# A change to a kernel

A Trainium2 kernel in raw Bass. Each change is traced through the code before it is run; then its result is given, and at the end why.

## The inputs

From the reference program:

~~~python
D_MODEL = 1024
BATCH = 1
SEQ = 512
DEPTH = 1
HEAD_DIM = 64
N_ATTN_HEADS = 8
ATTN_WIDTH = N_ATTN_HEADS * HEAD_DIM
N_CONV_GROUPS = 8
CONV_WIDTH = D_MODEL - ATTN_WIDTH
CONV_K = 3
IN_WIDTH = 3 * ATTN_WIDTH + 3 * CONV_WIDTH
DILATED_BRANCHES = ((128, 1), (512, 4), (2048, 16))
MAX_HALF = max(w // 2 for w, _ in DILATED_BRANCHES)
Q_BLOCK = 128
N_EXPERTS = 32
TOP_K = 4
D_FF = D_MODEL
SWIGLU_ALPHA = 1.702
SWIGLU_LIMIT = 7.0
EXPERT_BLOCK = 256
RMS_EPS = 1e-5
NEG_INF = -1e30
kernel_name = "hybrid_dilated_attn_shortconv_moe_encoder"
_drawn_inputs = setup_inputs
def setup_inputs(seed: int = 0) -> dict:
    key = jax.random.key(seed)
    ks = jax.random.split(key, 16)
    f32 = jnp.float32
    def gain(k, n):
        return jnp.ones((DEPTH, n), f32) + 0.02 * jax.random.normal(k, (DEPTH, n), f32)
    return {
        "x": jax.random.normal(ks[0], (BATCH, SEQ, D_MODEL), f32),
        "mix_norm_g": gain(ks[1], D_MODEL),
        "w_in": jax.random.normal(ks[2], (DEPTH, D_MODEL, IN_WIDTH), f32) * D_MODEL ** -0.5,
        "conv_w": jax.random.normal(ks[3], (DEPTH, CONV_K, CONV_WIDTH), f32) * CONV_K ** -0.5,
        "attn_out_norm_g": gain(ks[4], ATTN_WIDTH),
        "conv_out_norm_g": gain(ks[5], CONV_WIDTH),
        "w_out": jax.random.normal(ks[6], (DEPTH, D_MODEL, D_MODEL), f32) * D_MODEL ** -0.5,
        "ffn_norm_g": gain(ks[7], D_MODEL),
        "w_router": jax.random.normal(ks[8], (DEPTH, D_MODEL, N_EXPERTS), f32) * D_MODEL ** -0.5,
        "b_router": 0.01 * jax.random.normal(ks[9], (DEPTH, N_EXPERTS), f32),
        "w_gate_up": jax.random.normal(ks[10], (DEPTH, N_EXPERTS, D_MODEL, 2 * D_FF), f32) * D_MODEL ** -0.5,
        "b_gate_up": 0.01 * jax.random.normal(ks[11], (DEPTH, N_EXPERTS, 2 * D_FF), f32),
        "w_down": jax.random.normal(ks[12], (DEPTH, N_EXPERTS, D_FF, D_MODEL), f32) * D_FF ** -0.5,
        "b_down": 0.01 * jax.random.normal(ks[13], (DEPTH, N_EXPERTS, D_MODEL), f32),
        "final_norm_g": jnp.ones((D_MODEL,), f32) + 0.02 * jax.random.normal(ks[14], (D_MODEL,), f32),
    }
def setup_inputs(seed=0):
    import zlib
    import numpy as np
    out = dict(_drawn_inputs(seed))
    spreads = {}
    factors = {'b_gate_up': 8.0, 'b_down': 8.0, 'final_norm_g': 2.873}
    for name, (base, spread) in spreads.items():
        noise = np.random.default_rng([zlib.crc32(name.encode()), seed]).standard_normal(out[name].shape)
        drawn = base * np.exp(spread * noise) if base else spread * noise
        out[name] = __import__('jax').numpy.asarray(drawn.astype(out[name].dtype))
    for name, factor in factors.items():
        out[name] = (out[name] * factor).astype(out[name].dtype)
    return out
~~~

## The kernel

This version passes the check below. Parts that the changes do not touch are left out, as marked.

~~~python
from contextlib import ExitStack
import math
import concourse.bass as bass
from concourse import mybir
P = 128
F32 = mybir.dt.float32
F32R = mybir.dt.float32r
I32 = mybir.dt.int32
U32 = mybir.dt.uint32
ALU = mybir.AluOpType
ACT = mybir.ActivationFunctionType
AX = mybir.AxisListType
SEQ, D_MODEL = 512, 1024
TT = SEQ // P
KD = D_MODEL // P
HEADS, HEAD_DIM = 8, 64
# ... lines 17 to 21 left out
D_FF = D_MODEL
EPS = 1e-5
LIMIT, ALPHA = 7.0, 1.702
CHUNK = 2048
RAW_FRONT, SPLIT_FRONT = 4, 2
RAW = 12
GU_CHUNKS = D_MODEL // P
DN_CHUNKS = D_FF // (2 * P)
JOB = GU_CHUNKS + DN_CHUNKS
IN_FLIGHT = 3
BODY = 1
TURNS = BODY * JOB // RAW
FIRST = 2
TILE = 96
# ... lines 36 to 41 stand in the diff
NONE = 65535
MASKED = -1e30
def front_chunks():
# ... lines 45 to 53 left out
def build(nc, x, mix_norm_g, w_in, conv_w, attn_out_norm_g, conv_out_norm_g, w_out, ffn_norm_g,
          w_router, b_router, w_gate_up, b_gate_up, w_down, b_down, final_norm_g, out):
    chunks = front_chunks()
    N_IN = len(chunks)
    N_FRONT = N_IN + D_MODEL // (2 * P)
    tiles_of = [TT if c[0] == "v" else 2 for c in chunks]
    first_tile = [sum(tiles_of[:i]) for i in range(N_IN + 1)]
# ... lines 61 to 63 left out
    ctx = ExitStack()
    def sb(name, shape, dt=F32):
        return ctx.enter_context(nc.sbuf_tensor(name, shape, dt))
    def sem(name):
        return ctx.enter_context(nc.semaphore(name))
    def overlay(offset, *tensors):
        with ExitStack() as c:
            if offset:
                c.enter_context(nc.sbuf_tensor(f"before_{tensors[0][0]}", [P, offset // 4], F32))
            got = [c.enter_context(nc.sbuf_tensor(n, s, d)) for n, s, d in tensors]
        return got if len(got) > 1 else got[0]
    with ctx:
        raw01 = sb("raw01", [P, RAW_FRONT, CHUNK])
        with ExitStack() as front_only:
            hi01 = front_only.enter_context(nc.sbuf_tensor("hi01", [P, SPLIT_FRONT, CHUNK], F32R))
            lo01 = front_only.enter_context(nc.sbuf_tensor("lo01", [P, SPLIT_FRONT, CHUNK], F32R))
# ... lines 80 to 100 left out
        w_r = sb("w_r", [P, KD, E])
        b_r = sb("b_r", [P, E])
        K, W = 1024, 896
        merged = overlay(0, ("merged", [P, KD, SEQ], F32))
        sq_x = overlay(0, ("sq_x", [P, D_MODEL], F32))
        xnT_hi, xnT_lo = overlay(16 * K, ("xnT_hi", [P, KD, SEQ], F32R), ("xnT_lo", [P, KD, SEQ], F32R))
        qk_hi, qk_lo = overlay(48 * K, ("qk_hi", [P, 2, 2, SEQ], F32R), ("qk_lo", [P, 2, 2, SEQ], F32R))
        v_sb = overlay(64 * K, ("v_sb", [P, TT, AW], F32))
        x_sb = overlay(64 * K, ("x_sb", [P, TT, D_MODEL], F32))
        probs, pT = overlay(80 * K, ("probs", [P, TT, SEQ], F32), ("pT", [P, 2, TT, SEQ], F32))
        diff, step4, step16, seen, seen_b, seen_c = overlay(
            80 * K, ("diff", [P, W], I32), ("step4", [P, W], I32), ("step16", [P, W], I32),
            ("seen", [P, W], F32), ("seen_b", [P, W], F32), ("seen_c", [P, W], F32))
        absd, log_m, bias_h, gb_sb, gc_sb, u_sb, z_sb, sq_sb, tap = overlay(
            104 * K, ("absd", [P, W], F32), ("log_m", [P, W], F32), ("bias_h", [P, 2, W], F32),
            ("gb_sb", [P, SEQ], F32), ("gc_sb", [P, SEQ], F32), ("u_sb", [P, 2, SEQ], F32),
            ("z_sb", [P, SEQ + 2], F32), ("sq_sb", [P, 2, SEQ], F32), ("tap", [P, SEQ], F32))
        mT_hi, mT_lo = overlay(16 * K, ("mT_hi", [P, KD, SEQ], F32R), ("mT_lo", [P, KD, SEQ], F32R))
        x1 = overlay(48 * K, ("x1", [P, TT, D_MODEL], F32))
        x1T = overlay(64 * K, ("x1T", [P, KD, SEQ], F32))
        xn = x1
        sq_x1 = overlay(126 * K, ("sq_x1", [P, D_MODEL], F32))
        pick_1, chosen_p = overlay(64 * K, ("pick_1", [P, TT, TILE], F32), ("chosen_p", [P, TT, TOPK, E], F32))
        pick, iota_n = overlay(28 * K, ("pick", [P, TT, TILE], F32), ("iota_n", [P, TILE], F32))
        empty = overlay(88 * K, ("empty", [P, ROWS // P * 4], U32))
        (logits, top_v, top_i, top_f, gexp, gsum, chosen, mask, rank, dest_f, dest, entry,
         iota_e, base_e, before, cnt_f, token, token_1) = overlay(
            92 * K, ("logits", [P, TT, E], F32), ("top_v", [P, TT, 8], F32), ("top_i", [P, TT, 8], U32),
# ... lines 129 to 133 left out
            ("token", [P, TT], F32), ("token_1", [P, TT], F32))
        raw_b = overlay(32 * K, ("raw_b", [P, 2, CHUNK], F32))
        raw_f = overlay(0, ("raw_f", [P, 2, CHUNK], F32))
# ... lines 137 to 148 stand in the diff
        params_loaded = sem("params_loaded")
        g_mix_loaded = sem("g_mix_loaded")
        front_loaded = [sem(f"front_loaded{i}") for i in range(RAW_FRONT)]
# ... lines 152 to 186 left out
        b_gu_loaded, b_dn_loaded = sem("b_gu_loaded"), sem("b_dn_loaded")
        b_gu_spread, b_dn_spread = sem("b_gu_spread"), sem("b_dn_spread")
        w_loaded = [sem(f"w_loaded{i}") for i in range(RAW)]
        w_used = sem("w_used")
        gather_list_loaded, x_gathered = sem("gather_list_loaded"), sem("x_gathered")
        x_got_cleared = sem("x_got_cleared")
# ... lines 193 to 199 stand in the diff
        sum_loaded = [sem(f"sum_loaded{t}") for t in range(TT)]
        ss_f_ready, var_f_ready, std_f_ready = sem("ss_f_ready"), sem("var_f_ready"), sem("std_f_ready")
        rstd_f_ready, out_ready, out_stored = sem("rstd_f_ready"), sem("out_ready"), sem("out_stored")
        def raw_slot(m):
            for ring in (raw01, raw_a, raw_d, raw_b, raw_e, raw_c):
                if m < ring.shape[1]:
                    return ring[:, m, :]
                m -= ring.shape[1]
        def gu_chunk(n, i):
            return i if n == 0 else n * JOB - DN_CHUNKS + i
        def dn_chunk(n, i):
            return n * JOB + 2 * GU_CHUNKS + i
        def last_dn_chunk(i):
            return FIRST * JOB - DN_CHUNKS + i
        def later(first, b, step):
            return first if isinstance(b, int) and b == 0 else b * step + first
        assert BODY * JOB == TURNS * RAW
        def expert(j):
            return j % E if isinstance(j, int) else j & (E - 1)
        def round_(j):
            return j // E if isinstance(j, int) else j >> (E.bit_length() - 1)
        def fixed(eng, value):
            return value if isinstance(value, int) else eng.snap(eng.to_reg(value))
        def job_no(eng, n, b):
            return fixed(eng, later(n, b, BODY))
        def turns_of(eng, b):
            return [fixed(eng, later(16 * (turn + 1), b, 16 * TURNS)) for turn in range(TURNS + 2)]
        def is_split(i):
            return next(c[0] for n, c in enumerate(chunks) if i < first_tile[n + 1]) == "qk"
        def conv_tile(c):
            return [t for i in range(N_IN) if chunks[i][0] == "conv" for t in range(first_tile[i], first_tile[i + 1])][c]
# ... lines 231 to 234 left out
        def first_half(ring, n):
            return ring[:, 0, :].rearrange("p (k two n) -> p k two n", k=KD, two=2)[:, :, n, :]
        def bodies(eng):
            eng.wait_ge(extra_ready, 1)
            extra = eng.value_load(extra_sb[0:1, 0:1], min_val=0, max_val=ROUNDS - 1)
            jobs = extra * E + (E - FIRST + BODY - 1)
            return eng.snap(jobs if BODY == 1 else (jobs * 171) >> 9)
        def wait_used(eng, s):
            if s < N_IN:
                eng.wait_ge(proj_ready, first_tile[s + 1])
            elif (s - N_IN) % 2 == 0:
                eng.wait_ge(mix_half_used, (s - N_IN) // 2 + 1)
            else:
                eng.wait_ge(mix_ready, 2 * TT * ((s - N_IN) // 2 + 1))
        block = ctx.enter_context(nc.Block())
        @block.sync
        def _(sp):
            for t in range(TT):
                sp.dma_start(x_sb[:, t, :], x[0, t * P:(t + 1) * P, :]).then_inc(x_loaded[t], 16)
            w_in_v = w_in[0].rearrange("(k p) n -> p k n", p=P)
            for s in range(N_FRONT):
                if s >= RAW_FRONT:
                    sp.wait_ge(front_hi, s - RAW_FRONT + 1)
                    sp.wait_ge(front_lo, s - RAW_FRONT + 1)
                slot = raw01[:, s % RAW_FRONT, :]
                for n in range(2):
                    if s < N_IN:
                        c = chunks[s][1 + n]
                        src = w_in_v[:, :, c * P:(c + 1) * P]
                        dst = slot.rearrange("p (k two n) -> p k two n", k=KD, two=2)[:, :, n, :]
                    else:
                        c = 2 * (s - N_IN) + n
                        src, dst = w_out[0, c * P:(c + 1) * P, :], slot[:, n * D_MODEL:(n + 1) * D_MODEL]
                    sp.dma_start(dst, src).then_inc(first_loaded[n] if s == 0 else front_loaded[s % RAW_FRONT], 16)
            def load_gu(e, i, m, b, turns):
                wait_slot(m, b, turns)
# ... lines 271 to 278 stand in the diff
                if m >= RAW:
                    sp.wait_ge(w_used, used)
                    return
                if m < RAW_FRONT:
                    s = N_IN + m
                    sp.wait_ge(front_hi, s + 1)
                    sp.wait_ge(front_lo, s + 1)
                elif m == RAW_FRONT:
                    sp.wait_ge(conv_ready, NC_)
                    sp.wait_ge(sq_attn_summed, NA)
                    sp.wait_ge(sq_conv_summed, NC_)
                    sp.wait_ge(scores_taken, HEADS * TT)
                elif m == RAW_FRONT + 2:
                    sp.wait_ge(lists_emptied, 16)
                elif m == RAW_FRONT + 3:
                    wait_used(sp, N_FRONT - 1)
                elif m == RAW_FRONT + 5:
                    sp.wait_ge(ss_1_ready, TT)
                elif m == RAW_FRONT + 6:
                    sp.wait_ge(router_ready, TT)
            def job(n, b=0):
                j, turns = job_no(sp, n, b), turns_of(sp, b)
                e, before_e = fixed(sp, expert(j)), fixed(sp, expert(j - 1))
                for i in range(GU_CHUNKS):
                    load_gu(e, i, gu_chunk(n, i), b, turns)
                for i in range(DN_CHUNKS):
                    load_dn(before_e, i, dn_chunk(n - 1, i), b, turns)
            for i in range(GU_CHUNKS):
                load_gu(0, i, i, 0, turns_of(sp, 0))
            job(1)
            count = bodies(sp)
            with sp.Fori(0, count) as b:
                for n in range(FIRST, FIRST + BODY):
                    job(n, b)
            turns = turns_of(sp, count)
            last_e = fixed(sp, expert(later(FIRST - 1, count, BODY)))
            for i in range(DN_CHUNKS):
                load_dn(last_e, i, last_dn_chunk(i), count, turns)
            sp.wait_ge(extra_ready, 1)
            sp.wait_ge(lists_ready, 16 * TT * TOPK)
            sp.dma_start(g_fin_row[:, :], final_norm_g.partition_broadcast(P)).then_inc(g_fin_loaded, 16)
            stored, used = (fixed(sp, later(FIRST * n, count, BODY * n)) for n in (16, JOB))
            sp.wait_ge(y_stored, stored)
            sp.wait_ge(w_used, used)
            for t in range(TT):
                sp.dma_start(raw01[:, t, 0:D_MODEL], sum_rows[t * P:(t + 1) * P, :]).then_inc(sum_loaded[t], 16)
            for t in range(TT):
                sp.wait_ge(out_ready, t + 1)
                sp.dma_start(out[0, t * P:(t + 1) * P, :], raw01[:, t, 0:D_MODEL]).then_inc(out_stored, 16)
            sp.wait_ge(out_stored, 16 * TT)
        @block.gpsimd
        def _(pool):
# ... lines 331 to 359 left out
            def bias(h):
# ... lines 361 to 363 left out
                made(pool.tensor_scalar(bias_h[:, h % 2, :], absd[:, :], -slope * HEAD_DIM ** 0.5, None, ALU.mult))
                pool.tensor_tensor(bias_h[:, h % 2, :], bias_h[:, h % 2, :], log_m[:, :], ALU.add)\
                    .then_inc(bias_ready, 1)
            bias(0)
            per_p = [(g_merge[:, 0:NA], attn_out_norm_g[0].rearrange("(k p) -> p k", p=P)),
                     (g_merge[:, NA:KD], conv_out_norm_g[0].rearrange("(k p) -> p k", p=P)),
# ... lines 370 to 373 left out
                     (g_ffn_row[:, :], ffn_norm_g[0].partition_broadcast(P)),
                     (b_r[:, :], b_router[0].partition_broadcast(P)),
# ... lines 376 to 378 left out
            def convolve(c):
                dst = merged[:, NA + c, :]
                pool.wait_ge(proj_taken, conv_tile(CONV_DONE[c]) + 1)
                made(pool.tensor_tensor(z_sb[:, 1:SEQ + 1], gc_sb[:, :], u_sb[:, c % 2, :], ALU.mult))
                made(pool.tensor_scalar(dst, z_sb[:, 0:SEQ], conv_c[:, 0, c:c + 1], None, ALU.mult))
                for i in (1, 2):
                    made(pool.tensor_scalar(tap[:, :], z_sb[:, i:SEQ + i], conv_c[:, i, c:c + 1], None, ALU.mult))
                    made(pool.tensor_tensor(dst, dst, tap[:, :], ALU.add))
                pool.tensor_tensor(dst, dst, gb_sb[:, :], ALU.mult).then_inc(conv_ready, 1)
# ... lines 388 to 393 left out
            for c in range(1, NC_):
                convolve(c)
            pool.wait_ge(scores_ready, HEADS * TT)
            for t in range(TT):
                pool.dma_start(x1[:, t, :], x[0, t * P:(t + 1) * P, :]).then_inc(x_again, 16)
            pool.wait_ge(pair_ready, NA)
            made(pool.memset(empty[:, :], NONE))
            pool.dma_start(lists.rearrange("(p r) c -> p (r c)", p=P), empty[:, :]).then_inc(lists_emptied, 16)
            pool.iota(iota_e[:, :], pattern=[[1, E]], base=0, channel_multiplier=0,
                      allow_small_or_imprecise_dtypes=True).then_inc(consts_made, 1)
            pool.iota(base_e[:, :], pattern=[[LIST, E]], base=0, channel_multiplier=0,
# ... lines 405 to 417 left out
            for t in range(2, TT):
                pool.wait_ge(xn_scaled, t + 1)
                pool.tensor_tensor(xn[:, t, :], xn[:, t, :], g_ffn_row[:, :], ALU.mult).then_inc(xn_pool_ready, 1)
            last_token = pool.to_reg(SEQ - 1)
            def list_row(j):
                return fixed(pool, expert(j) * LIST + round_(j) * TILE)
            def load_list(dst, row, done):
                pool.dma_start(dst[0:TILE, :], lists[bass.ds(row, TILE), :]).then_inc(done, 16)
            def gather(j):
                row, lists_, turned = list_row(j), fixed(pool, j * 16 - 16), fixed(pool, j * 2)
                pool.wait_ge(x_gathered, j * 16 - 16)
                load_list(gather_list, row, gather_list_loaded)
                pool.wait_ge(xn_stored, 16 * TT)
                pool.wait_ge(gather_list_loaded, lists_)
                pool.wait_ge(got_turned, turned)
                gather_rows()
            def gather_rows():
                pool.indirect_dma_start(out=x_got[0:TILE, :], out_offset=None, in_=xn_rows,
                                        in_offset=bass.IndirectOffsetOnAxis(ap=gather_list[0:TILE, 0:1], axis=0),
                                        bounds_check=last_token, oob_is_err=False).then_inc(x_gathered, 16)
            def scatter(j, after):
                pool.wait_ge(y_ready, fixed(pool, j + 1))
                then = after()
                pool.wait_ge(x1_stored, 16 * TT)
                pool.wait_ge(lists_ready, 16 * TT * TOPK)
                pool.indirect_dma_start(out=sum_rows, in_=y_out[0:TILE, :], in_offset=None,
                                        out_offset=bass.IndirectOffsetOnAxis(ap=scatter_list[0:TILE, 0:1], axis=0),
# ... lines 445 to 454 stand in the diff
                load_list(scatter_list, row, scatter_list_loaded)
            pool.wait_ge(x_got_cleared, 1)
            pool.wait_ge(xn_stored, 16 * TT)
# ... lines 458 to 461 left out
            pool.wait_ge(entry_made, 1)
            pool.wait_ge(entry_ready, 1)
            for n in range(TT * TOPK):
# ... lines 465 to 472 stand in the diff
                gather(j + 1)
                if n > 1:
# ... lines 475 to 486 stand in the diff
            with pool.Fori(0, count) as b:
                for n in range(FIRST, FIRST + BODY):
                    job(n, b)
            end = fixed(pool, later(FIRST, count, BODY))
            dn_loads = fixed(pool, later(FIRST * 16, count, BODY * 16))
            row = scatter(end - 2, lambda: list_row(end - 1))
            pool.wait_ge(b_dn_loaded, dn_loads)
            load_scatter_list(end - 1, row)
            spread_dn()
            stored = scatter(end - 1, lambda: fixed(pool, end * 16))
# ... lines 497 to 499 left out
        def _(act):
# ... lines 501 to 512 left out
            def split_front(s):
                act.wait_ge(front_loaded[s % RAW_FRONT], front_loads(s))
                if s >= SPLIT_FRONT:
                    wait_used(act, s - SPLIT_FRONT)
                act.activation(hi01[:, s % SPLIT_FRONT, :], raw01[:, s % RAW_FRONT, :], ACT.Copy)\
                   .then_inc(front_hi, 1)
# ... lines 519 to 536 left out
            for s in range(3):
                for n in range(tiles_of[s]):
                    take(s, n)
                if s < 2:
                    split_front(s + 2)
# ... lines 542 to 553 left out
            for h in range(HEADS):
# ... lines 555 to 557 left out
                split_front(s + 1)
                act.wait_ge(max_ready, h + 1)
                for t in range(TT):
                    act.activation(probs[:, t, :], probs[:, t, :], ACT.Exp, bias=neg_max[:, h * TT + t:h * TT + t + 1],
                                   scale=HEAD_DIM ** -0.5, accum_out=den[:, h * TT + t:h * TT + t + 1])\
# ... lines 563 to 570 left out
                    square_conv((h - 5) // 2)
            take(N_IN - 2, 1)
            take_pair(NA - 1)
# ... lines 574 to 587 stand in the diff
            def split_merged(k):
                if k >= NA:
                    act.wait_ge(conv_ready, k - NA + 1)
                act.activation(mT_hi[:, k, :], merged[:, k, :], ACT.Copy, scale=g_merge[:, k:k + 1])\
# ... lines 592 to 595 left out
            split_front(N_IN + 1)
            square_conv(3)
            for k in range(NA, KD):
                split_merged(k)
            act.wait_ge(var_g_ready, 1)
            act.activation(std_g, std_g, ACT.Sqrt).then_inc(std_g_ready, 1)
            act.wait_ge(probs_turned, HEADS * TT)
            load_bias_gu(0)
            load_bias_dn(0)
            split_front(N_IN + 2)
            split_front(N_IN + 3)
            def square_x1(t):
                act.wait_ge(mix_taken, TT * 2 + 2 * t + 2)
                act.dma_start(sum_rows[t * P:(t + 1) * P, :], x1[:, t, :]).then_inc(x1_stored, 16)
                if t:
                    act.wait_ge(ss_1_ready, t)
                act.activation(sq_x1[:, :], x1[:, t, :], ACT.Square, accum_out=ss_1[:, t:t + 1])\
# ... lines 613 to 631 left out
            for t in range(TT):
                act.activation(xn[:, t, :], x1[:, t, :], ACT.Copy, scale=rstd_1[:, t:t + 1]).then_inc(xn_scaled, 1)
# ... lines 634 to 641 left out
            def turned(j, dst, bank_ready, ready):
                for g in range(2):
                    act.wait_ge(bank_ready, j * 2 + (g + 1))
                    act.activation(dst[:, g * TT:(g + 1) * TT, :].rearrange("p k n -> p (k n)"), bank[6 + g][:, 0:TT * TILE],
                                   ACT.Copy).then_inc(ready, 1)
            def sigmoid(j):
# ... lines 648 to 654 stand in the diff
                act.activation(y_out[0:TILE, :], y_out[0:TILE, :], ACT.Copy,
                               scale=scatter_list[0:TILE, 1:2].bitcast(F32)).then_inc(y_ready, 1)
            turned(0, xT, got_turned, xT_ready)
            sigmoid(0)
            def job(n, b=0):
                j = job_no(act, n, b)
                load_bias_gu(j)
# ... lines 662 to 668 stand in the diff
            job(1)
            count = bodies(act)
            with act.Fori(0, count) as b:
                for n in range(FIRST, FIRST + BODY):
                    job(n, b)
# ... lines 674 to 680 stand in the diff
                act.wait_ge(sum_loaded[t], 16)
                if t:
                    act.wait_ge(ss_f_ready, t)
                act.activation(y_out[:, :], raw01[:, t, 0:D_MODEL], ACT.Square, accum_out=ss_f[:, t:t + 1])\
# ... lines 685 to 688 left out
        def _(dve):
# ... lines 690 to 701 left out
            dve.scalar_tensor_tensor(absd[:, :], absd[:, :], -1.0, absd[:, :], ALU.mult, ALU.max)\
               .then_inc(bits_ready, 1)
            for t in range(TT):
                dve.wait_ge(ss_x_ready, t + 1)
                dve.tensor_scalar(std_x[:, t:t + 1], ss_x[:, t:t + 1], 1.0 / D_MODEL, EPS, ALU.mult, ALU.add)\
# ... lines 707 to 710 left out
                dve.tensor_scalar(x_sb[:, t, :], x_sb[:, t, :], rstd_x[:, t:t + 1], None, ALU.mult)\
                   .then_inc(x_scaled, 1)
            def split_front(s):
                dve.wait_ge(front_hi, s + 1)
                dve.wait_ge(front_loaded[s % RAW_FRONT], front_loads(s))
                if s >= SPLIT_FRONT:
                    wait_used(dve, s - SPLIT_FRONT)
                dve.tensor_tensor(lo01[:, s % SPLIT_FRONT, :], raw01[:, s % RAW_FRONT, :],
                                  hi01[:, s % SPLIT_FRONT, :], ALU.subtract).then_inc(front_lo, 1)
# ... lines 720 to 726 left out
            for k in range(KD):
                dve.wait_ge(xnT_hi_ready, k + 1)
                dve.scalar_tensor_tensor(xnT_lo[:, k, :], bank[k][:, :], g_mix[:, k:k + 1], xnT_hi[:, k, :],
                                         ALU.mult, ALU.subtract).then_inc(xnT_lo_ready, 1)
# ... lines 731 to 756 left out
            for h in range(HEADS):
# ... lines 758 to 768 left out
                cols = slice(h * TT, (h + 1) * TT)
# ... lines 770 to 776 left out
                for t in range(TT):
                    dve.tensor_scalar(probs[:, t, :], probs[:, t, :], rden[:, h * TT + t:h * TT + t + 1], None,
                                      ALU.mult).then_inc(probs_ready, 1)
# ... lines 780 to 789 left out
            def split_merged(k):
                dve.wait_ge(mT_hi_ready, k + 1)
                dve.scalar_tensor_tensor(mT_lo[:, k, :], merged[:, k, :], g_merge[:, k:k + 1], mT_hi[:, k, :],
                                         ALU.mult, ALU.subtract).then_inc(mT_lo_ready, 1)
# ... lines 794 to 800 left out
            dve.tensor_reduce(ss_g, bank[7][:, 0:TT * KD].rearrange("p (t g k) -> p t g k", t=TT, g=2),
                                  AX.X, ALU.add).then_inc(sums_taken, 1)
            dve.wait_ge(sums_taken, 1)
            dve.tensor_scalar(std_g, ss_g, 1.0 / AW, EPS, ALU.mult, ALU.add).then_inc(var_g_ready, 1)
# ... lines 805 to 808 left out
            for t in range(TT):
                for n in range(2):
                    dve.wait_ge(mix_ready, 2 * t + n + 1)
                    dst = x1[:, t, n * 512:(n + 1) * 512]
                    dve.scalar_tensor_tensor(dst, bank[2 * t + n][:, :], rstd_g[:, 2 * t:2 * t + 1], dst,
                                             ALU.mult, ALU.add).then_inc(mix_taken, 1)
# ... lines 815 to 818 left out
            def add_conv(t):
                for n in range(2):
# ... lines 821 to 823 left out
                    dve.scalar_tensor_tensor(dst, bank[2 * t + n][:, :], rstd_g[:, 2 * t + 1:2 * t + 2], dst,
                                             ALU.mult, ALU.add).then_inc(mix_taken, 1)
# ... lines 826 to 838 left out
            dve.tensor_scalar(std_1, ss_1, 1.0 / D_MODEL, EPS, ALU.mult, ALU.add).then_inc(var_1_ready, 1)
# ... lines 840 to 856 left out
            def gain_xn(t):
                dve.wait_ge(xn_scaled, t + 1)
                dve.tensor_tensor(xn[:, t, :], xn[:, t, :], g_ffn_row[:, :], ALU.mult).then_inc(xn_dve_ready, 1)
# ... lines 860 to 863 left out
            did(dve.tensor_tensor(rank[:, :, :], bank[1][:, 0:TT * E].rearrange("p (t e) -> p t e", t=TT),
                                  base_e[:, :].unsqueeze(1).to_broadcast([P, TT, E]), ALU.add))
            dve.wait_ge(iota_n_made, 1)
            for t in range(TT):
                dve.tensor_scalar(pick[:, t, :], iota_n[:, :], rank[:, t, 0:1], mask[:, t, 0:1],
                                  ALU.is_equal, ALU.mult).then_inc(pick_ready, 1)
            gain_xn(1)
            dve.tensor_tensor(token_1[:, :], token[:, :], mask[:, :, 1], ALU.mult).then_inc(pick_1_ready, 1)
            for t in range(TT):
                dve.tensor_scalar(pick_1[:, t, :], iota_n[:, :], float(LIST), rank[:, t, 1:2],
                                  ALU.add, ALU.is_equal).then_inc(pick_1_ready, 1)
            for t in range(TT):
                did(dve.tensor_tensor(chosen_p[:, t, :, :], chosen[:, t, :, :],
                                      rank[:, t, :].unsqueeze(1).to_broadcast([P, TOPK, E]), ALU.mult))
            dve.wait_ge(places_1_ready, 1)
            dve.tensor_scalar(gather_list[0:TILE, 0:1], bank[4][0:TILE, 0:1], float(NONE), None, ALU.add)\
               .then_inc(list_1_ready, 1)
            did(dve.tensor_reduce(dest_f[:, :], chosen_p[:, :, :, :].rearrange("p t k e -> p (t k) e"), AX.X, ALU.add))
            did(dve.tensor_copy(dest[:, :], dest_f[:, :]))
            dve.wait_ge(gate_exp_ready, 1)
            did(dve.tensor_reduce(gsum[:, 0, :], gexp[:, :, :], AX.X, ALU.add))
            did(dve.reciprocal(gsum[:, 1, :], gsum[:, 0, :]))
            dve.wait_ge(entry_made, 1)
            for t in range(TT):
                ins = dve.tensor_scalar(entry[:, t * TOPK:(t + 1) * TOPK, 1].bitcast(F32), gexp[:, t, :],
                                        gsum[:, 1, t:t + 1], None, ALU.mult)
            ins.then_inc(entry_ready, 1)
            dve.wait_ge(counts_ready, 1)
            did(dve.tensor_reduce(cnt_f[:, 0:1], bank[5][:, 0:E], AX.X, ALU.max))
            did(dve.tensor_scalar(cnt_f[:, 1:2], cnt_f[:, 0:1], float(TILE), None, ALU.is_gt))
            for r in range(2, ROUNDS):
# ... lines 895 to 956 stand in the diff
                dve.wait_ge(ss_f_ready, t + 1)
                dve.tensor_scalar(std_f[:, t:t + 1], ss_f[:, t:t + 1], 1.0 / D_MODEL, EPS, ALU.mult, ALU.add)\
                   .then_inc(var_f_ready, 1)
# ... lines 960 to 962 left out
                row = raw01[:, t, 0:D_MODEL]
                dve.scalar_tensor_tensor(row, row, rstd_f[:, t:t + 1], g_fin_row[:, :], ALU.mult, ALU.mult)\
                   .then_inc(out_ready, 1)
        @block.tensor
        def _(pe):
# ... lines 968 to 971 left out
            for t in range(TT):
# ... lines 973 to 975 left out
                for k in range(KD):
# ... lines 977 to 979 left out
            def project(s, n, first=0, last=KD):
# ... lines 981 to 987 left out
                hi = hi01[:, s % 2, :].rearrange("p (k n) -> p k n", k=KD)
                lo = lo01[:, s % 2, :].rearrange("p (k n) -> p k n", k=KD)
                for k in range(first, last):
                    if i == 0:
                        pe.wait_ge(xnT_lo_ready, k + 1)
                    if chunks[s][0] == "v":
                        cols = slice(n * P, (n + 1) * P)
                        ins = product(bank[i % 2][:, 0:2 * P], xnT_hi[:, k, cols], xnT_lo[:, k, cols],
                                      hi[:, k, :], lo[:, k, :], k == 0, k == KD - 1)
                    else:
                        cols = slice(n * P, (n + 1) * P)
# ... lines 999 to 1073 left out
            for half in range(2):
                if half == 0:
                    pe.wait_ge(proj_taken, first_tile[N_IN])
                    pe.wait_ge(pair_taken, NA)
                for c in range(2):
# ... lines 1079 to 1083 left out
                    for t in range(TT):
                        for n in range(2):
# ... lines 1086 to 1094 left out
                            for i in range(2):
                                k, q, cols = 4 * half + 2 * c + i, slice(t * P, (t + 1) * P), \
# ... lines 1097 to 1111 left out
            for t in range(TT):
                pe.wait_ge(mask_ready, t + 1)
                ins = pe.matmul(bank[1][:, t * E:(t + 1) * E], before[:, :], mask[:, t, :], start=t == 0, stop=t == TT - 1)
                if t < TT - 1:
                    pe.matmul(bank[1][:, (t + 1) * E:TT * E], ones[:, :],
                              mask[:, t, :].unsqueeze(1).to_broadcast([P, TT - 1 - t, E]), start=False, stop=False)
# ... lines 1118 to 1123 left out
            for t in range(TT):
# ... lines 1125 to 1129 left out
                for k in range(KD):
# ... lines 1131 to 1141 left out
            def transpose_got(j):
                pe.wait_ge(x_gathered, j * 16)
                turn(x_got, got_turned)
            def turn(src, done):
                for g in range(2):
                    for k in range(TT):
                        ins = pe.transpose(bank[6 + g][:, k * TILE:(k + 1) * TILE],
# ... lines 1149 to 1167 stand in the diff
                w = raw_slot(m % RAW)
                for h in range(2):
                    k = 2 * i + h
                    first, last = k == 0, k == KD - 1
                    for r in range(GROUPS):
                        bank_, cols = bank[4 + r // 2], slice(r % 2 * QUARTER, (r % 2 + 1) * QUARTER)
                        at = h * D_MODEL + r * QUARTER
                        for c in range(GROUPS):
                            pe.matmul(bank_[c * GROUP:(c + 1) * GROUP, cols], aT[:, k, c * GROUP:(c + 1) * GROUP],
                                      w[:, at:at + QUARTER], start=first and r % 2 == 0, stop=last and r > 0)
                        at = h * D_MODEL + GROUPS * QUARTER
                        ins = pe.matmul(bank_[TILE:P, cols], aT[:, k, r * GROUP:(r + 1) * GROUP],
                                        w[:, at:at + QUARTER], start=first and r % 2 == 0, stop=last and r > 0)
                ins.then_inc(w_used, 1)
# ... lines 1182 to 1185 left out
            def job(n, b=0):
                j, turns = job_no(pe, n, b), turns_of(pe, b)
                pe.wait_ge(gu_taken, j)
                pe.wait_ge(xT_ready, j * 2 + 2)
# ... lines 1190 to 1198 stand in the diff
                for i in range(DN_CHUNKS):
                    m = dn_chunk(n - 1, i)
                    down(m, i, turns[m // RAW])
            job(1)
            count = bodies(pe)
            with pe.Fori(0, count) as b:
# ... lines 1205 to 1213 stand in the diff
_INS = ['x', 'mix_norm_g', 'w_in', 'conv_w', 'attn_out_norm_g', 'conv_out_norm_g', 'w_out', 'ffn_norm_g',
        'w_router', 'b_router', 'w_gate_up', 'b_gate_up', 'w_down', 'b_down', 'final_norm_g']
_OUTS = [((1, SEQ, D_MODEL), 'float32')]
# ... lines 1217 to 1233 left out
~~~

## The check

Each version is built for the chip and then run in the instruction-level simulator with its race detector on. The run must end, and the outputs must be finite and agree with the reference within bounds. A version can fail by a data race, a semaphore race, a deadlock, NaN or inf, wrong values, a read of memory that it has not written, or a refusal by the build. The simulator fills memory that was never written with NaN and refuses most reads of bytes that still belong to an earlier tile.

## Change 1, to the kernel above

~~~diff
--- before.py
+++ after.py
@@ -36,6 +36,7 @@
 GROUP = 32
 GROUPS = TILE // GROUP
 QUARTER = D_MODEL // 4
+COLS = P // GROUP
 ROUNDS = -(-SEQ // TILE)
 LIST = (ROUNDS + 1) * TILE
 ROWS = E * LIST
@@ -137,12 +138,16 @@
         xT, aT, x_got = overlay(16 * K, ("xT", [P, KD, TILE], F32), ("aT", [P, KD, TILE], F32),
                                 ("x_got", [P, D_MODEL], F32))
         gate_in, lin_in, sig_in = overlay(
-            48 * K, ("gate_in", [P, D_FF], F32), ("lin_in", [P, D_FF], F32), ("sig_in", [P, D_FF], F32))
+            48 * K, ("gate_in", [P, GROUPS, QUARTER], F32), ("lin_in", [P, GROUPS, QUARTER], F32),
+            ("sig_in", [P, GROUPS, QUARTER], F32))
         y_out, raw_c, raw_d = overlay(64 * K, ("y_out", [P, D_MODEL], F32), ("raw_c", [P, 2, CHUNK], F32),
                                       ("raw_d", [P, 1, CHUNK], F32))
-        b_bc, raw_a, raw_e = overlay(98 * K, ("b_bc", [P, 3 * D_FF], F32), ("raw_a", [P, 2, CHUNK], F32),
+        b_dn, b_row, b_gu, raw_a, raw_e = overlay(98 * K, ("b_dn", [P, 2 * D_FF], F32), ("b_row", [P, 2, QUARTER], F32),
+                                     ("b_gu", [P, 2, QUARTER], F32), ("raw_a", [P, 2, CHUNK], F32),
                                      ("raw_e", [P, 1, CHUNK], F32))
         g_fin_row = overlay(92 * K, ("g_fin_row", [P, D_MODEL], F32))
+        with ExitStack() as expert_banks:
+            gu_bank = expert_banks.enter_context(nc.psum_tensor("gu_bank", [P, GROUPS, 512], F32))
         bank = [ctx.enter_context(nc.psum_tensor(f"bank{i}", [P, 512], F32)) for i in range(8)]
         x_loaded = [sem(f"x_loaded{t}") for t in range(TT)]
         x_again = sem("x_again")
@@ -193,7 +198,7 @@
         got_turned, xT_ready = sem("got_turned"), sem("xT_ready")
         gu_taken, gate_clamped, lin_clamped = sem("gu_taken"), sem("gate_clamped"), sem("lin_clamped")
         sig_ready, lin_gated, act_ready = sem("sig_ready"), sem("lin_gated"), sem("act_ready")
-        act_turned, aT_ready = sem("act_turned"), sem("aT_ready")
+        aT_ready, b_row_cleared = sem("aT_ready"), sem("b_row_cleared")
         y_taken, y_ready = sem("y_taken"), sem("y_ready")
         scatter_list_loaded, y_stored = sem("scatter_list_loaded"), sem("y_stored")
         g_fin_loaded = sem("g_fin_loaded")
@@ -271,8 +276,8 @@
                 sp.dma_start(raw_slot(m % RAW), w_gate_up[0, e, i * P:(i + 1) * P, :]).then_inc(w_loaded[m % RAW], 16)
             def load_dn(e, i, m, b, turns):
                 wait_slot(m, b, turns)
-                sp.dma_start(raw_slot(m % RAW).rearrange("p (i n) -> p i n", i=2),
-                             w_down[0, e, 2 * i * P:2 * (i + 1) * P, :].rearrange("(i p) n -> p i n", p=P))\
+                sp.dma_start(raw_slot(m % RAW),
+                             w_down[0, e].rearrange("(p i h) n -> i p (h n)", p=P, i=DN_CHUNKS)[i])\
                   .then_inc(w_loaded[m % RAW], 16)
             def wait_slot(m, b, turns):
                 used = fixed(sp, later(m - (RAW - 1), b, BODY * JOB)) if m >= RAW else 0
@@ -445,10 +450,8 @@
                                         bounds_check=last_token, oob_is_err=False,
                                         compute_op=ALU.add).then_inc(y_stored, 16)
                 return then
-            def spread_gu():
-                pool.partition_broadcast(b_bc[:, 0:2 * D_FF], b_bc[0:1, 0:2 * D_FF]).then_inc(b_gu_spread, 1)
             def spread_dn():
-                pool.partition_broadcast(b_bc[:, 2 * D_FF:3 * D_FF], b_bc[0:1, 2 * D_FF:3 * D_FF]).then_inc(b_dn_spread, 1)
+                pool.partition_broadcast(b_dn[:, 0:D_FF], b_dn[0:1, 0:D_FF]).then_inc(b_dn_spread, 1)
             def load_scatter_list(j, row):
                 if not (isinstance(j, int) and j == 0):
                     pool.wait_ge(y_stored, j * 16)
@@ -465,8 +468,6 @@
                 pool.indirect_dma_start(out=lists, out_offset=bass.IndirectOffsetOnAxis(ap=dest[:, n:n + 1], axis=0),
                                         in_=entry[:, n, :], in_offset=None, bounds_check=last_place,
                                         oob_is_err=False).then_inc(lists_ready, 16)
-            pool.wait_ge(b_gu_loaded, 16)
-            spread_gu()
             pool.wait_ge(lists_ready, 16 * TT * TOPK)
             def job(n, b=0):
                 j = job_no(pool, n, b)
@@ -475,12 +476,9 @@
                     dn_loads = scatter(j - 2, lambda: fixed(pool, j * 16))
                 else:
                     dn_loads = j * 16
-                gu_loads = fixed(pool, j * 16 + 16)
                 pool.wait_ge(b_dn_loaded, dn_loads)
-                pool.wait_ge(b_gu_loaded, gu_loads)
                 row = list_row(j - 1)
                 spread_dn()
-                spread_gu()
                 load_scatter_list(j - 1, row)
             job(1)
             count = bodies(pool)
@@ -574,14 +572,17 @@
             split_front(N_IN)
             square_conv(2)
             def load_bias_gu(j):
-                if not (isinstance(j, int) and j == 0):
-                    act.wait_ge(gu_taken, j)
-                act.dma_start(b_bc[0:1, 0:2 * D_FF], b_gate_up[0, bass.ds(fixed(act, expert(j)), 1), :])\
+                if isinstance(j, int) and j == 0:
+                    act.wait_ge(b_row_cleared, 1)
+                else:
+                    act.wait_ge(b_gu_spread, j)
+                row = b_gate_up[0, bass.ds(fixed(act, expert(j)), 1), :]
+                act.dma_start(b_row[0:P:GROUP, :, :], row.rearrange("o (two q n) -> (o q) two n", two=2, q=COLS))\
                    .then_inc(b_gu_loaded, 16)
             def load_bias_dn(j):
                 if not (isinstance(j, int) and j == 0):
                     act.wait_ge(y_taken, j)
-                act.dma_start(b_bc[0:1, 2 * D_FF:3 * D_FF], b_down[0, bass.ds(fixed(act, expert(j)), 1), :])\
+                act.dma_start(b_dn[0:1, 0:D_FF], b_down[0, bass.ds(fixed(act, expert(j)), 1), :])\
                    .then_inc(b_dn_loaded, 16)
             wait_used(act, N_IN - 1)
             act.wait_ge(params_loaded, 16 * 9)
@@ -648,7 +649,7 @@
                 act.wait_ge(gate_clamped, j + 1)
                 if not (isinstance(j, int) and j == 0):
                     act.wait_ge(act_ready, j)
-                act.activation(sig_in[0:TILE, :], gate_in[0:TILE, :], ACT.Sigmoid, scale=ALPHA).then_inc(sig_ready, 1)
+                act.activation(sig_in[:, :, :], gate_in[:, :, :], ACT.Sigmoid, scale=ALPHA).then_inc(sig_ready, 1)
             def scale_y(j):
                 act.wait_ge(scatter_list_loaded, j * 16 + 16)
                 act.wait_ge(y_taken, j + 1)
@@ -662,7 +663,6 @@
                 if n > 1:
                     scale_y(j - 2)
                     load_bias_dn(j - 1)
-                turned(j - 1, aT, act_turned, aT_ready)
                 turned(j + 1, xT, got_turned, xT_ready)
                 sigmoid(j)
             turned(1, xT, got_turned, xT_ready)
@@ -674,7 +674,6 @@
             end = fixed(act, later(FIRST, count, BODY))
             scale_y(end - 2)
             load_bias_dn(end - 1)
-            turned(end - 1, aT, act_turned, aT_ready)
             scale_y(end - 1)
             act.activation(std_f[:, 0:1], ss_1[:, 0:1], ACT.Sqrt)
             for t in range(TT):
@@ -895,62 +894,75 @@
                 did(dve.scalar_tensor_tensor(cnt_f[:, 1:2], cnt_f[:, 0:1], float(r * TILE), cnt_f[:, 1:2],
                                              ALU.is_gt, ALU.add))
             dve.tensor_copy(extra_sb[:, :], cnt_f[:, 1:2]).then_inc(extra_ready, 1)
+            def spread_gu():
+                dve.stream_shuffle(b_gu[:, :, :], b_row[:, :, :], [0] * GROUP).then_inc(b_gu_spread, 1)
             def clamp(j, used):
                 dve.wait_ge(b_gu_spread, j + 1)
                 dve.wait_ge(w_used, used)
                 if isinstance(j, int) and j == 0:
                     dve.wait_ge(xn_stored, 16 * TT)
                 else:
-                    dve.wait_ge(act_turned, j * 2)
-                for n in range(2):
-                    cols = slice(n * 512, (n + 1) * 512)
-                    dve.tensor_tensor(gate_in[0:TILE, cols], bank[n][0:TILE, :], b_bc[0:TILE, cols], ALU.add)
-                dve.tensor_tensor(lin_in[0:TILE, 0:512], bank[2][0:TILE, :], b_bc[0:TILE, D_FF:D_FF + 512], ALU.add)
-                for g in range(GROUPS):
-                    ins = dve.tensor_tensor(lin_in[g * GROUP:(g + 1) * GROUP, 512:1024], bank[g][TILE:P, :],
-                                            b_bc[TILE:P, D_FF + 512:2 * D_FF], ALU.add)
-                ins.then_inc(gu_taken, 1)
+                    dve.wait_ge(aT_ready, j)
+                gate_b, lin_b = (b_gu[:, n, :].unsqueeze(1).to_broadcast([P, GROUPS, QUARTER]) for n in range(2))
+                dve.tensor_tensor(gate_in[:, :, :], gu_bank[:, :, 0:QUARTER], gate_b, ALU.add)
+                dve.tensor_tensor(lin_in[:, :, :], gu_bank[:, :, QUARTER:2 * QUARTER], lin_b, ALU.add)\
+                   .then_inc(gu_taken, 1)
                 dve.wait_ge(gu_taken, j + 1)
-                dve.tensor_scalar(gate_in[0:TILE, :], gate_in[0:TILE, :], LIMIT, None, ALU.min).then_inc(gate_clamped, 1)
-                dve.tensor_scalar(lin_in[0:TILE, :], lin_in[0:TILE, :], LIMIT, -LIMIT, ALU.min, ALU.max)\
+                dve.tensor_scalar(gate_in[:, :, :], gate_in[:, :, :], LIMIT, None, ALU.min).then_inc(gate_clamped, 1)
+                dve.tensor_scalar(lin_in[:, :, :], lin_in[:, :, :], LIMIT, -LIMIT, ALU.min, ALU.max)\
                    .then_inc(lin_clamped, 1)
             def gate(j):
                 dve.wait_ge(gate_clamped, j + 1)
                 dve.wait_ge(lin_clamped, j + 1)
-                dve.scalar_tensor_tensor(lin_in[0:TILE, :], lin_in[0:TILE, :], 1.0, gate_in[0:TILE, :],
+                dve.scalar_tensor_tensor(lin_in[:, :, :], lin_in[:, :, :], 1.0, gate_in[:, :, :],
                                          ALU.add, ALU.mult)\
                    .then_inc(lin_gated, 1)
                 dve.wait_ge(lin_gated, j + 1)
                 dve.wait_ge(sig_ready, j + 1)
-                dve.tensor_tensor(lin_in[0:TILE, :], lin_in[0:TILE, :], sig_in[0:TILE, :], ALU.mult).then_inc(act_ready, 1)
+                dve.tensor_tensor(lin_in[:, :, :], lin_in[:, :, :], sig_in[:, :, :], ALU.mult).then_inc(act_ready, 1)
+            def turn_act(j, used):
+                dve.wait_ge(act_ready, j + 1)
+                if not (isinstance(j, int) and j == 0):
+                    dve.wait_ge(w_used, used)
+                dve.transpose(aT[:, :, :].rearrange("p k (r t) -> p k r t", r=GROUPS),
+                              lin_in[:, :, :].rearrange("p r (f k) -> p k r f", k=KD)).then_inc(aT_ready, 1)
             def take_y(j, used):
                 dve.wait_ge(b_dn_spread, j + 1)
                 dve.wait_ge(w_used, used)
                 if not (isinstance(j, int) and j == 0):
                     dve.wait_ge(y_stored, j * 16)
                 places = [(bank[4], 0), (bank[4], QUARTER), (bank[5], 0)]
-                dve.tensor_tensor(y_out[0:TILE, 0:512], bank[4][0:TILE, :], b_bc[0:TILE, 2 * D_FF:2 * D_FF + 512], ALU.add)
+                dve.tensor_tensor(y_out[0:TILE, 0:512], bank[4][0:TILE, :], b_dn[0:TILE, 0:512], ALU.add)
                 dve.tensor_tensor(y_out[0:TILE, 512:768], bank[5][0:TILE, 0:QUARTER],
-                                  b_bc[0:TILE, 2 * D_FF + 512:2 * D_FF + 768], ALU.add)
+                                  b_dn[0:TILE, 512:768], ALU.add)
                 for g, (bank_, col) in enumerate(places):
                     ins = dve.tensor_tensor(y_out[g * GROUP:(g + 1) * GROUP, 768:1024], bank_[TILE:P, col:col + QUARTER],
-                                            b_bc[TILE:P, 2 * D_FF + 768:3 * D_FF], ALU.add)
+                                            b_dn[TILE:P, 768:1024], ALU.add)
                 ins.then_inc(y_taken, 1)
+            dve.memset(b_row[:, :, :], 0.0).then_inc(b_row_cleared, 1)
+            dve.wait_ge(b_gu_loaded, 16)
+            spread_gu()
             clamp(0, GU_CHUNKS)
             gate(0)
+            turn_act(0, 0)
+            dve.wait_ge(b_gu_loaded, 32)
+            spread_gu()
             def job(n, b=0):
                 j = job_no(dve, n, b)
-                if n > 1:
-                    take_y(j - 2, later(dn_chunk(n - 2, DN_CHUNKS - 1) + 1, b, BODY * JOB))
                 clamp(j, later(gu_chunk(n, GU_CHUNKS - 1) + 1, b, BODY * JOB))
                 gate(j)
+                done = fixed(dve, later(dn_chunk(n - 1, DN_CHUNKS - 1) + 1, b, BODY * JOB))
+                gu_loads = fixed(dve, j * 16 + 32)
+                turn_act(j, done)
+                dve.wait_ge(b_gu_loaded, gu_loads)
+                take_y(j - 1, done)
+                spread_gu()
             job(1)
             count = bodies(dve)
             with dve.Fori(0, count) as b:
                 for n in range(FIRST, FIRST + BODY):
                     job(n, b)
             end = fixed(dve, later(FIRST, count, BODY))
-            take_y(end - 2, later(FIRST * JOB - DN_CHUNKS, count, BODY * JOB))
             take_y(end - 1, later(FIRST * JOB, count, BODY * JOB))
             dve.wait_ge(g_fin_loaded, 16)
             for t in range(TT):
@@ -1149,19 +1161,15 @@
                                            src[0:TILE, (g * TT + k) * P:(g * TT + k + 1) * P],
                                            ident[0:TILE, 0:TILE])
                     ins.then_inc(done, 1)
-            def turn_act(j):
-                pe.wait_ge(act_ready, j + 1)
-                turn(lin_in, act_turned)
             def gate_up(m, i, loads):
                 pe.wait_ge(w_loaded[m % RAW], loads)
                 w = raw_slot(m % RAW)
                 first, last = i == 0, i == GU_CHUNKS - 1
+                w = w.rearrange("p (two q n) -> p q two n", two=2, q=COLS)
                 for r in range(GROUPS):
-                    for c in range(GROUPS):
-                        pe.matmul(bank[r][c * GROUP:(c + 1) * GROUP, :], xT[:, i, c * GROUP:(c + 1) * GROUP],
-                                  w[:, r * 512:(r + 1) * 512], start=first, stop=last)
-                    ins = pe.matmul(bank[r][TILE:P, :], xT[:, i, r * GROUP:(r + 1) * GROUP], w[:, 1536:2048],
-                                    start=first, stop=last)
+                    for c in range(COLS):
+                        ins = pe.matmul(gu_bank[c * GROUP:(c + 1) * GROUP, r, :], xT[:, i, r * GROUP:(r + 1) * GROUP],
+                                        w[:, c], start=first, stop=last)
                 ins.then_inc(w_used, 1)
             def down(m, i, loads):
                 pe.wait_ge(w_loaded[m % RAW], loads)
@@ -1190,9 +1198,7 @@
                 for i in range(GU_CHUNKS):
                     m = gu_chunk(n, i)
                     gate_up(m, i, turns[m // RAW])
-                    if i == 3:
-                        turn_act(j - 1)
-                pe.wait_ge(aT_ready, j * 2)
+                pe.wait_ge(aT_ready, j)
                 transpose_got(j + 1)
                 if n > 1:
                     pe.wait_ge(y_taken, j - 1)
@@ -1205,9 +1211,8 @@
                 for n in range(FIRST, FIRST + BODY):
                     job(n, b)
             end, turns = fixed(pe, later(FIRST, count, BODY)), turns_of(pe, count)
-            turn_act(end - 1)
             pe.wait_ge(y_taken, end - 1)
-            pe.wait_ge(aT_ready, end * 2)
+            pe.wait_ge(aT_ready, end)
             for i in range(DN_CHUNKS):
                 m = last_dn_chunk(i)
                 down(m, i, turns[m // RAW])
~~~

### Trace

1. The hunks, in order.
- Constants: `COLS = P // GROUP` = 4.
- SBUF overlays: `gate_in`, `lin_in`, `sig_in` become [P, 3, 256]. `b_bc` is split into `b_dn`, `b_row`, `b_gu` at 98K. `gu_bank` [P, 3, 512] is added in PSUM under banks 0 to 2.
- Semaphores: `act_turned` goes, `b_row_cleared` comes.
- SP: `load_dn` takes `w_down` rows in the order (p i h).
- Pool: `spread_gu` and its `b_gu_loaded` waits go; `spread_dn` works on `b_dn`.
- ACT: `load_bias_gu` writes four partitions of `b_row`, and waits `b_row_cleared` for job 0 or `b_gu_spread` later. `sigmoid` covers 128 partitions. The `turned(..., aT, act_turned, ...)` calls go.
- DVE: `spread_gu` by `stream_shuffle`, `clamp` from `gu_bank`, new `turn_act` by `transpose`, `memset` of `b_row`, and a new order within `job`.
- PE: `turn_act` goes, `gate_up` writes `gu_bank`, and the `aT_ready` counts are halved.

2. Space. `b_dn` takes 8 KiB, `b_row` 2 KiB, `b_gu` 2 KiB: 12 KiB in all, equal to the old `3 * D_FF` floats. `raw_a` therefore still starts at 110K. The three activation buffers shrink from 12 KiB to 9 KiB at 48K, below `y_out` at 64K. `gu_bank` is 3 × 2 KiB per partition, released before the eight `bank` tensors are allocated, so it lies on banks 0 to 2. No growth.

3. Is the weight and bias layout consistent? `gate_up` views `w` as [p, q, two, n], so `w[:, c]` is 2 × 256 = 512 columns: gate columns c·256 onward, then linear columns c·256 onward. The output is partitions 32c to 32c+31 of one bank, 512 fp32, exactly a bank. `b_row[0:P:GROUP]` receives (q, two, n), so partition 32q holds both bias pieces of quarter q. `stream_shuffle` with a list of 32 zeros copies lane 0 of each group of 32, giving `b_gu` the right quarter. Consistent.

4. Does the transpose match `load_dn`? `lin_in` partition 32c+t, column f·8+k holds feature 256c+8f+k. The 32×32 turn puts it at partition 32c+f, index k, token 32r+t, that is feature 8p+k with p = 32c+f. `load_dn` brings row p·8 + 2i + h for chunk i, half h, and `down` uses k = 2i+h. Features agree. VectorE's 32×32 block transpose, as the Trainium skill describes it for this engine, is what is needed here.

5. Who writes `b_row` before it is read? The shuffle reads all 128 partitions while the DMA writes only partitions 0, 32, 64, 96, so `dve.memset(b_row[:, :, :], 0.0).then_inc(b_row_cleared, 1)` must run first. The DMA for job 0 waits `act.wait_ge(b_row_cleared, 1)`, and the shuffle waits `dve.wait_ge(b_gu_loaded, 16)`. Bytes are covered. The question left is whether ACT can reach past that wait.

6. Where does ACT wait? `load_bias_gu(0)` is called directly after `act.wait_ge(probs_turned, HEADS * TT)`, and the diff does not move that call. After it, in ACT's own program order, come `load_bias_dn(0)`, `split_front(N_IN + 2)`, `split_front(N_IN + 3)`, the `square_x1` definition, and later `act.activation(xn[:, t, :], ..., scale=rstd_1[...]).then_inc(xn_scaled, 1)`. A wait in a stream holds what follows it in that stream, so none of these issues until `b_row_cleared` is 1.

7. Where does DVE clear? The only increment of the new semaphore is the `memset`, which stands after `take_y`'s definition and after `dve.tensor_copy(extra_sb[:, :], ...).then_inc(extra_ready, 1)`. Before it, in DVE order, stand the x1 loop with `dve.wait_ge(mix_ready, 2 * t + n + 1)`, the `var_1_ready` step, and `gain_xn(1)`, which executes `dve.wait_ge(xn_scaled, 2)`. Also before it stands `dve.wait_ge(gate_exp_ready, 1)`.

8. Can `xn_scaled` reach 2 without ACT passing step 6? Its printed increment is ACT's loop `for t in range(TT): act.activation(xn[:, t, :], ...)`, after `load_bias_gu(0)`. Pool's printed uses of `xn_scaled` are waits. `xn` scaling also needs `rstd_1`, which rests on `ss_1`, and `ss_1` is the accumulator of `square_x1` on ACT, again after the blocked call. So ACT waits for DVE's memset, and DVE waits for ACT's `xn_scaled`: a cycle with no data dependence on timing.

9. Is there an earlier link in the same cycle? `split_front(N_IN + 2)` on ACT makes `front_hi` reach N_IN+3. DVE's `split_front` begins `dve.wait_ge(front_hi, s + 1)`, so the low half of that chunk cannot be made either; the DVE calls for these late chunks are in left-out lines. `down`-side SP slots m < 4 also wait `front_hi` at `N_IN + m + 1`, so the weight loads into slots 2 and 3 stall too. The stall spreads to SP and DVE, and PE's second mix half lacks its operands.

10. Could a left-out line clear the semaphore sooner? `b_row_cleared` is created by this diff, and left-out parts are untouched by the changes, so its one increment is the printed memset.

11. The remaining waits, briefly. The old job-0 load carried no wait, which is why the early call worked. For job 1, ACT waits `b_gu_spread` ≥ 1, met by the first DVE shuffle before `clamp(0)`; DVE then waits `b_gu_loaded` ≥ 32, which ACT issues at `load_bias_gu(j)` in job 1. That ring would close, if job 0 were reached. `turn_act(j, done)` waits `w_used` for the down chunks of j−1, which PE runs after `aT_ready` ≥ j, given by `turn_act(j - 1)`; it closes. `take_y(j - 1, done)` on DVE waits `y_stored` ≥ 16(j−1), whose scatter in Pool's job j covers j−2; it closes as well.

12. Does anything fail before the stall? `memset`, `stream_shuffle` and `transpose` have 4-byte SBUF operands on VectorE; `gate_b` is a stride-0 SBUF broadcast beside one PSUM input, within the rule of at most one PSUM tensor input. `b_row` steps partitions through dim 0 only. Matmul outputs stay in one bank each. No refusal follows from the printed rules; whether the builder accepts the 4-D transpose pattern is not stated by the Trainium skill. No new access executes before ACT blocks, so no race on the new buffers precedes it.

13. Weighing. The layouts, sizes and per-job semaphore counts agree. The wait placed inside `load_bias_gu(0)` is certain to block on every schedule, since DVE's clear lies behind `gain_xn(1)`, which needs work ACT does only after that wait. The forecast is a deadlock in the run, with a build refusal of the transpose pattern as the small remainder.

Verdict before the run: it deadlocks (chance of passing: 3 in 100).

### Result

The version deadlocked.

~~~text
DeadlockException: Deadlock detected!
simulate(): machine quiescent with 9 timeline(s) still parked — deadlock:
  Core 0: ACT waits for DVE, DVE waits for ACT.
  The program has branches, so an instruction said to be still to come may never run.
  Core 0: ACT is stuck at I-961 (DMACopy, kernel.py:580): b_row_cleared (Sem216) is 0 and must be >= 1. DVE I-1715 (Memset, kernel.py:942) would add 1, but comes 106 instructions after I-1540, where DVE is stuck.
  Core 0: DVE is stuck at I-1540 (EventSemaphore, just before kernel.py:717): front_hi (Sem126) is 14 and must be >= 15. ACT I-965 (Activation, kernel.py:515) would add 1, but comes 3 instructions after I-961, where ACT is stuck; 1 more instruction would add to it.
  Core 0: SP is stuck at I-119 (EventSemaphore, just before kernel.py:276): front_hi (Sem126) is 14 and must be >= 15. ACT I-965 (Activation, kernel.py:515) would add 1, but comes 3 instructions after I-961, where ACT is stuck; 1 more instruction would add to it.
  Core 0: PL is stuck at I-549 (Iota, kernel.py:420): mix_ready (Sem156) is 8 and must be >= 16. PE I-3201 (Matmult, kernel.py:983) would add 1, but comes 55 instructions after I-3138, where PE is stuck; 7 more instructions would add to it.
  Core 0: PE is stuck at I-3138 (EventSemaphore, just before kernel.py:981): front_lo (Sem127) is 14 and must be >= 15. DVE I-1541 (
~~~

## Trying a fix

Steps 6, 7 and 9 found it: ACT parks on b_row_cleared (0 of 1), DVE on front_hi (14 of 15), 106 instructions before its memset. Clear before ACT's call. Against step 11, b_gu_loaded ends at 16·end, while DVE's last job waits for 16·(end + 1); spread within each job.

~~~diff
--- before.py
+++ after.py
@@ -802,4 +802,5 @@
             dve.wait_ge(sums_taken, 1)
             dve.tensor_scalar(std_g, ss_g, 1.0 / AW, EPS, ALU.mult, ALU.add).then_inc(var_g_ready, 1)
+            dve.memset(b_row[:, :, :], 0.0).then_inc(b_row_cleared, 1)
             dve.wait_ge(std_g_ready, 1)
             did(dve.reciprocal(rstd_g, std_g))
@@ -940,5 +941,4 @@
                                             b_dn[TILE:P, 768:1024], ALU.add)
                 ins.then_inc(y_taken, 1)
-            dve.memset(b_row[:, :, :], 0.0).then_inc(b_row_cleared, 1)
             dve.wait_ge(b_gu_loaded, 16)
             spread_gu()
@@ -946,16 +946,14 @@
             gate(0)
             turn_act(0, 0)
-            dve.wait_ge(b_gu_loaded, 32)
-            spread_gu()
             def job(n, b=0):
                 j = job_no(dve, n, b)
+                gu_loads = fixed(dve, j * 16 + 16)
+                dve.wait_ge(b_gu_loaded, gu_loads)
+                spread_gu()
                 clamp(j, later(gu_chunk(n, GU_CHUNKS - 1) + 1, b, BODY * JOB))
                 gate(j)
                 done = fixed(dve, later(dn_chunk(n - 1, DN_CHUNKS - 1) + 1, b, BODY * JOB))
-                gu_loads = fixed(dve, j * 16 + 32)
                 turn_act(j, done)
-                dve.wait_ge(b_gu_loaded, gu_loads)
                 take_y(j - 1, done)
-                spread_gu()
             job(1)
             count = bodies(dve)
~~~

ACT already waits var_g_ready before load_bias_gu(0), so DVE reaches the memset beside it. b_row, at 106K to 108K, lies over absd and log_m; their last reader, Pool's bias, likely precedes DVE's last head through bias_ready. Job j now needs exactly j + 1 loads and spreads before clamp(j), which closes at the loop's end. The risk is a left-out reader of those bytes, or wrong values in the expert phase, which has not yet run. Chance of passing: 80 in 100.

The patched version passed the check.

The run confirms that both engines get past the front and that the last trip ends; no chip ran it. The patch cures the fault. No run tested the move of the clear or the new count alone. The shuffle for the next job no longer stands at the end of a job. The order after the last reader of `absd` and `log_m` rests on a guess at left-out lines. Pool's stream, after `pair_ready`, was another place for the clear.

## Why change 1 failed

The rule is from the code: each engine runs its stream in order, so a wait blocks all that follows it, and the increment that meets it must not stand behind that work on another engine. Before the change `load_bias_gu(0)` had no wait of its own, and Pool's job j waited for `j * 16 + 16`, a count that the loads reach on every trip. The second rule is that a wait for the next job's load needs that load on the last trip too.

A chip would hang too: the hang page of the Trainium skill lists an unsatisfiable set of semaphore waits as a cause of hangs.

The trace in hindsight. The forecast of a deadlock was right. Steps 6 to 9 decided it, and step 9 named the `front_hi` link that the message prints; step 7's `gain_xn(1)` link is real but lies later.

Step 9 is false in "`down`-side SP slots m < 4": these are `load_gu` chunks, since `gu_chunk(0, i)` is i.

Step 13 is false in "per-job semaphore counts agree". Step 11 holds for the wait of 32 that it follows, but it did not follow the bias ring to the last job, where it does not close. ACT loads 16 × `end` in all, but DVE's last job, j = `end - 1`, waits `j * 16 + 32` = 16 × `end` + 16. That second deadlock was not run; the patched version's `j * 16 + 16` removes it.

Step 9's late DVE calls were left out, and the message settles that DVE was parked in one. Step 12's doubt about building is settled: it built.

To carry over. When a change puts a new wait into an early helper on one engine, check that its only increment does not lie, on the other engine, behind work the waiting engine does afterwards. When a load wait is moved one trip ahead, count the loads on the last trip.
